# A change to a kernel

A Trainium2 kernel in Tile for eight cores. Each change is traced through the code before it is run; then its result is given, and at the end why.

## The inputs

From the reference program:

~~~python
D_MODEL = 1024
BATCH = 1
SEQ = 256
DEPTH = 2
GRID_W = 64
CTX_LEN = 256
EPS = 1e-6
ROPE_THETA = 10000.0
Q_BLOCK = 128
N_MOD = 6
CHUNK = 128
A_GROUPS = 4
A_WIDTH = 512
A_HEAD = A_WIDTH // A_GROUPS
B_WIDTH = 512
POOL_WINDOWS = (2, 4, 8, 16)
B_GROUP = B_WIDTH // len(POOL_WINDOWS)
AB_IN = 2 * A_WIDTH + B_WIDTH
AB_OUT = A_WIDTH + B_WIDTH
HEAD_DIM = 64
C_HEADS = 8
C_KV_HEADS = 2
C_Q = C_HEADS * HEAD_DIM
C_KV = C_KV_HEADS * HEAD_DIM
D_HEADS = 8
D_NOPE = 64
D_ROPE = 32
D_V = 64
Q_RANK = 384
KV_RANK = 256
OFF_KC = C_Q
OFF_VC = OFF_KC + C_KV
OFF_CQ = OFF_VC + C_KV
OFF_CKV = OFF_CQ + Q_RANK
OFF_KR = OFF_CKV + KV_RANK
CD_IN = OFF_KR + D_ROPE
CD_OUT = C_HEADS * HEAD_DIM + D_HEADS * D_V
D_FF = 2816
N_EXPERTS = 8
TOP_K = 2
D_FF_EXPERT = 2816
kernel_name = "hybrid_diffusion_prefix_trunk"
_drawn_inputs = setup_float32
def setup_float32(seed: int = 0) -> dict:
    key = jax.random.key(0)
    ks = iter(jax.random.split(key, 32))
    n_even = (DEPTH + 1) // 2
    n_odd = DEPTH // 2
    D = D_MODEL
    def nrm(shape, scale):
        return scale * jax.random.normal(next(ks), shape, jnp.float32)
    def gain(shape):
        return 1.0 + 0.1 * jax.random.normal(next(ks), shape, jnp.float32)
    return {
        "x": nrm((BATCH, SEQ, D), 1.0),
        "c": nrm((BATCH, D), 1.0),
        "ctx": nrm((BATCH, CTX_LEN, D), 1.0),
        "c_ctx": nrm((D,), 1.0),
        "ada_w": nrm((DEPTH, D, N_MOD * D), D ** -0.5),
        "ada_b": nrm((DEPTH, N_MOD * D), 0.02),
        "ab_w_in": nrm((n_even, D, AB_IN), D ** -0.5),
        "a_v_gain": gain((n_even, A_WIDTH)),
        "a_w_s": nrm((n_even, A_GROUPS, CHUNK, CHUNK), CHUNK ** -0.5),
        "a_b_s": gain((n_even, A_GROUPS, CHUNK)),
        "b_w_pool": nrm((n_even, len(POOL_WINDOWS), B_GROUP, B_GROUP), B_GROUP ** -0.5),
        "b_scale": gain((n_even, B_WIDTH)),
        "ab_w_out": nrm((n_even, AB_OUT, D), AB_OUT ** -0.5),
        "ffn_w_gate": nrm((n_even, D, D_FF), D ** -0.5),
        "ffn_w_up": nrm((n_even, D, D_FF), D ** -0.5),
        "ffn_w_down": nrm((n_even, D_FF, D), D_FF ** -0.5),
        "cd_w_in": nrm((n_odd, D, CD_IN), D ** -0.5),
        "c_q_gain": gain((n_odd, HEAD_DIM)),
        "c_k_gain": gain((n_odd, HEAD_DIM)),
        "d_cq_gain": gain((n_odd, Q_RANK)),
        "d_ckv_gain": gain((n_odd, KV_RANK)),
        "d_w_uq": nrm((n_odd, Q_RANK, D_HEADS * (D_NOPE + D_ROPE)), Q_RANK ** -0.5),
        "d_w_ukv": nrm((n_odd, KV_RANK, D_HEADS * (D_NOPE + D_V)), KV_RANK ** -0.5),
        "cd_w_out": nrm((n_odd, CD_OUT, D), CD_OUT ** -0.5),
        "moe_router": nrm((n_odd, D, N_EXPERTS), D ** -0.5),
        "moe_w_gate": nrm((n_odd, N_EXPERTS, D, D_FF_EXPERT), D ** -0.5),
        "moe_w_up": nrm((n_odd, N_EXPERTS, D, D_FF_EXPERT), D ** -0.5),
        "moe_w_down": nrm((n_odd, N_EXPERTS, D_FF_EXPERT, D), D_FF_EXPERT ** -0.5),
        "final_gain": gain((D,)),
    }
def setup_float32(seed=0):
    import zlib
    import numpy as np
    out = dict(_drawn_inputs(seed))
    spreads = {}
    factors = {'c_q_gain': 8.0, 'c_k_gain': 7.016, 'd_cq_gain': 3.794}
    for name, (base, spread) in spreads.items():
        noise = np.random.default_rng([zlib.crc32(name.encode()), seed]).standard_normal(out[name].shape)
        drawn = base * np.exp(spread * noise) if base else spread * noise
        out[name] = __import__('jax').numpy.asarray(drawn.astype(out[name].dtype))
    for name, factor in factors.items():
        out[name] = (out[name] * factor).astype(out[name].dtype)
    return out
def setup_inputs():
    return {k: jnp.asarray(v).astype(jnp.bfloat16) for k, v in setup_float32(0).items()}
~~~

## The kernel

This version passes the check below. Parts that the changes do not touch are left out, as marked.

~~~python
import numpy as np
import concourse.bass as bass
from concourse import mybir
BF = mybir.dt.bfloat16
F32 = mybir.dt.float32
H = mybir.dt.float16
I32 = mybir.dt.int32
ACT = mybir.ActivationFunctionType
OP = mybir.AluOpType
AX = mybir.AxisListType
G = [list(range(8))]
A8 = ("core_a", "core_b", "hbm")
EPS = 1e-6
NE = 8
FS = 352
MT = [(0, 128), (128, 128), (256, 96)]
MX = [0, 128, 224]
def input_shard_spec():
    return {
        "ada_w": (None, None, A8),
        "ada_b": (None, A8),
        "a_w_s": (None, None, ("core_b", "hbm"), None),
# ... lines 23 to 30 left out
def _pool_table():
    t = np.zeros((8, 96, 4, 64), np.float32)
    for r in range(8):
        s = min(max(32 * r - 8, 0), 208)
        for g, w in enumerate((2, 4, 8, 16)):
            for i in range(32):
                pos = 32 * r + i
# ... lines 38 to 42 left out
                for v in range(2):
                    t[r, 48 * v + pos - s, g, 32 * v + i] -= 1.0
    return t
def _rope(rot):
    ax = rot // 2
    t = np.arange(256)
    inv = 10000.0 ** (-np.arange(0, ax, 2, dtype=np.float32) / ax)
    ang = np.concatenate([(t // 64)[:, None] * inv, (t % 64)[:, None] * inv], -1).astype(np.float32)
    return np.cos(ang), np.sin(ang)
def _rope_table():
    out = np.zeros((8, 64, 192), np.float32)
    cc, sc = _rope(64)
    cd, sd = _rope(32)
    for r in range(8):
# ... lines 57 to 62 left out
        out[r, 32:, 128:160] = 1.0
    return out
def kernel(tc, ins, outs):
    nc = tc.nc
    V, S, T, P = nc.vector, nc.scalar, nc.tensor, nc.gpsimd
# ... lines 68 to 72 left out
    def sbpool(name, **kw):
        p = tc.sbuf_pool(name=name, bufs=1, **kw)
        es.append(p)
        return p.__enter__()
    wp = sbpool("wts")
    pers = sbpool("pers")
    cur = [pers]
    def phase(name):
        if cur[0] is not pers:
            es.pop().__exit__(None, None, None)
        cur[0] = sbpool(name, reuse_waits="tile") if name else pers
    psp = tc.psum_pool(name="ps", bufs=8)
    pp = psp.__enter__()
    def bank(dt=F32):
        return pp.tile([128, 512 if dt == F32 else 1024], dt, name="bank", tag="bank")
    PERS = set("cm zero iota1 iotaf eps dum xc s16a s16b vrow rtb gqk rtr ident triu onesD ones1 ct cth sil silf vec mine0 mine1 mt0 mt1 mods0 mods1 "
               "sc1_0 sc2_0 sc1_1 sc2_1 xT tmp sq hN rb h2 h1 rtf hb hm lg top nv0 ex".split())
    nrs = [0]
    def table(f, src=None):
        return S.activation(dum[:], eps[0:1, 0:1] if src is None else src, f, bias=eps[0:1, 0:1], scale=0.0)
    def rsq(dst, src, after=None):
        nrs[0] += 1
        t = at(list(dst.shape), F32, f"rsq{nrs[0]}")
        i = S.activation(t[:], src, ACT.Sqrt, bias=eps[0:dst.shape[0], 0:1])
        if after is not None:
            tc.add_manual_dep(i.ins, after.ins.name, NOSYNC, reason="table order")
        V.reciprocal(dst, t[:])
    def wt(shape, off, name, dt=BF):
        return wp.tile(shape, dt, name=name, tag=name, offset=off)
    def at(shape, dt, name, **kw):
        return (pers if name in PERS else cur[0]).tile(shape, dt, name=name, tag=name, **kw)
# ... lines 104 to 111 left out
    NOSYNC = mybir.DependencyInfo(mybir.DependencyClass.NoSync, mybir.DependencyReason.DATA)
    SYNC = mybir.DependencyInfo(mybir.DependencyClass.Sync, mybir.DependencyReason.DATA)
    gate = [None]
    depth = [2]
    def ldw(out, in_):
        i = ld(out=out, in_=in_)
        if gate[0] is not None:
            tc.add_manual_dep(i.ins, gate[0].ins.name, SYNC, reason="bulk load behind the exchange")
        if len(bulk) >= depth[0]:
            tc.add_manual_dep(i.ins, bulk[-depth[0]].ins.name, SYNC, reason="bulk load depth")
        bulk.append(i)
    def lds(out, in_):
        i = ld(out=out, in_=in_)
        tc.add_manual_dep(i.ins, bulk[-1].ins.name, NOSYNC, reason="small load behind the bulk load")
    xd, cd_ = ins["x"], ins["ctx"]
    vrow = at([96, 128], BF, "vrow")
    def lds2(out, in_):
        lds(out, in_)
    la = nc.scalar.dma_start
    GU = 11328
    DN = 6144
# ... lines 133 to 143 left out
    def kp(src):
        return src.rearrange("(k p) n -> p k n", p=128)
    ada = ins["ada_w"]
    cm = at([128, 256], H, "cm")
# ... lines 148 to 150 left out
    def rows(p):
        return nc.s_assert_within(32 * p - 8 + 8 * ((7 - p) // 7) - 8 * (p // 7), 0, 208), nc.s_assert_within(128 * (p // 4), 0, 128)
    def own(p):
        return nc.s_assert_within(8 - 8 * ((7 - p) // 7) + 8 * (p // 7), 0, 16)
    def vload(a, b, src, q=nc.sync.dma_start):
        q(out=vrow[a:b, :], in_=src.rearrange("(k p) -> k p", p=128))
# ... lines 157 to 165 left out
    for q, p, src, tt in chunks:
        q(out=tt[:], in_=src[0, bass.ds(rows(p)[1], 128), :])
    ldw(out=w_ada0[:, 4:8, :], in_=kp(ada[0, 512:1024, :]))
    for v, (q, p, src, tt) in enumerate(chunks):
        q(out=th[48 * v:48 * v + 48, :], in_=src[0, bass.ds(rows(p)[0], 48), :])
    win = ins["ab_w_in"]
    def ld_in(i):
        for h in range(2):
            ldw(out=w_in[i][:, 4 * h:4 * h + 4, :], in_=kp(win[0, 512 * h:512 * h + 512, 512 * i:512 * i + 512]))
    w_gu = [wt([128, 16 * FS], e * GU, f"w_gu{e}") for e in range(NE)]
    w_dn = [wt([128, 3, 1024], 8 * GU + e * DN, f"w_dn{e}") for e in range(NE)]
    def ld_down(dst, src):
        ldw(out=dst[:, 0:2, :], in_=src[0:256, :].rearrange("(m p) n -> p m n", p=128))
        ldw(out=dst[0:96, 2, :], in_=src[256:352, :])
    def ld_gu(es_, parts=(0, 1)):
        for e in es_:
            for a in parts:
                nm = ("moe_w_gate", "moe_w_up")[a]
                ldw(out=w_gu[e][:, 8 * FS * a:8 * FS * a + 8 * FS].rearrange("p (k n) -> p k n", k=8), in_=kp(ins[nm][0, e]))
    ld_in(1)
    idh = cm[:, 0:128]
    ident = at([128, 128], BF, "ident")
    V.tensor_copy(ident[:], cm[:, 0:128])
    triu = at([128, 128], BF, "triu")
    onesD = at([128, 128], BF, "onesD")
    V.memset(onesD[:], 1.0 / 1024)
    zero = at([128, 128], BF, "zero")
    V.memset(zero[:], 0.0)
    ones1 = at([128, 128], BF, "ones1")
    V.memset(ones1[:], 1.0)
    iota1 = at([128, 256], BF, "iota1")
    P.iota(iota1[:], [[1, 256]], base=1, channel_multiplier=0, allow_small_or_imprecise_dtypes=True)
    iotaf = at([128, 512], H, "iotaf")
    P.iota(iotaf[:], [[1, 512]], base=1, channel_multiplier=0, allow_small_or_imprecise_dtypes=True)
    vt_ps = bank(BF)
    T.transpose(vt_ps[:, 0:16], vrow[0:16, :], ident[0:16, 0:16])
# ... lines 202 to 217 left out
    V.tensor_copy(vec[:, 0:28], vr_ps[:, 0:28])
    vgain, bscale, fgain = vec[:, 32:36], vec[:, 36:40], vec[:, 40:48]
    def warm(n, after, bk_=None):
        ps = bank() if bk_ is None else bk_
        for i in range(n):
            m_ = T.matmul(ps[:], zero[:], iotaf[:], start=True, stop=True)
            tc.add_manual_dep(m_.ins, after.ins.name, SYNC, reason="clock keep-alive")
    mis = []
    def ada_mods(l, w):
        ps = bank()
        pv = ps[:, 0:24].rearrange("p (i v) -> p i v", v=4)
        T.matmul(ps[:, 0:24], zero[:], iotaf[:, 0:24], start=True, stop=False, skip_group_check=True)
        for k in range(8):
            for i in range(6):
                T.matmul(pv[:, i, :], w[:, k, 128 * i:128 * i + 128], sil[:, k, :], start=False, stop=(k == 7), skip_group_check=True)
        m = at([128, 6, 2], F32, f"mine{l}")
        t = at([128, 6, 2], F32, f"mt{l}")
        vb = vec[:, 16 + 6 * l:22 + 6 * l].unsqueeze(2).to_broadcast([128, 6, 2])
        V.tensor_add(t[:], pv[:, :, 2:4], vb)
        mi = V.tensor_add(m[:], pv[:, :, 0:2], t[:])
# ... lines 238 to 240 left out
        M = every[:].rearrange("p r (i v) -> p (r i) v", v=2)
# ... lines 242 to 244 left out
        V.tensor_scalar_add(sc2[:], M[:, 32:40, :], 1.0)
        return dict(sh1=M[:, 0:8, :], sc1=sc1, g1=M[:, 16:24, :], sh2=M[:, 24:32, :], sc2=sc2, g2=M[:, 40:48, :])
    def xchg(out, in_, src=None, **kw):
        with tc.collective(replica_groups=G, shared_outs=[out], sems=1) as cc:
            (recv,) = cc.sems
            inc = cc.remote_dma_broadcast_einops(out, in_, remote_sem=recv, **kw)
            gate[0] = src or cc.last_trigger
            cc.wait_inc(recv, inc, acquire=[out])
    def xchg2(outs_, ins_, src=None, **kw):
        with tc.collective(replica_groups=G, shared_outs=[o[:] for o in outs_], sems=2) as cc:
            incs = [cc.remote_dma_broadcast_einops(o[:], i, remote_sem=r, **kw) for o, i, r in zip(outs_, ins_, cc.sems)]
            gate[0] = src or cc.last_trigger
            for o, r, n in zip(outs_, cc.sems, incs):
                cc.wait_inc(r, n, acquire=[o[:]])
    def gather(out, in_, pat, src=None, **kw):
        xchg(out, in_, src, repeat=pat, **kw)
    def a2a(out, in_, src=None, pat="R p S f -> S p R f"):
        xchg(out, in_, src, rearrange=pat)
# ... lines 263 to 266 left out
    def msq(i):
        t, n = tiles[i]
        return S.activation(junk[0:n, :], t[0:n, :], ACT.Square, scale=1.0 / 32, accum_out=ms[0:n, i:i + 1])
    msq(0)
    msq(1)
# ... lines 272 to 294 left out
    def token_t(i):
# ... lines 296 to 298 left out
        tc.add_manual_dep(ti.ins, mis[0].ins.name, NOSYNC, reason="modulation vectors first")
        pst = bank(H)
        pv = pst[:].rearrange("p (k t) -> p k t", k=8)
        for k in range(8):
            T.transpose(pv[:, k, 0:n], tn[0:n, 128 * k:128 * k + 128], idh[0:n, 0:n])
        if i:
            S.copy(out=hCH[i][:], in_=pv[:, :, 0:n])
        else:
            V.tensor_copy(hCH[i][:], pv[:, :, 0:n])
    token_t(0)
# ... lines 309 to 321 left out
    def mod1(ap, k, v, eng):
        sc, sh = m0["sc1"][:, k, v:v + 1], m0["sh1"][:, k, v:v + 1]
        if eng == 2:
            P.tensor_scalar(ap, ap, sc, sh, OP.mult, OP.add)
        elif eng:
            S.activation(ap, ap, ACT.Identity, bias=sh, scale=sc)
        else:
            V.tensor_scalar(ap, ap, sc, sh, OP.mult, OP.add)
    for v in range(2):
# ... lines 331 to 346 left out
    for g in range(4):
        for k in range(8):
            T.matmul(pu[:, g, :], w_in[0][:, k, 128 * g:128 * g + 128], hH[:, k, :, bass.ds(oT_, 32)], start=(k == 0), stop=(k == 7), skip_group_check=True)
    ug = at([128, 4, 64], F32, "ug")
    ugi = S.activation(ug[:], pu, ACT.Gelu)
# ... lines 352 to 369 left out
    for g in range(4):
        T.matmul(ppv[:, g, :], zb[:, 128 * g:128 * g + 128], pt[:, g, :], start=True, stop=True, skip_group_check=True)
    pool_t = at([128, 4, 64], H, "pool_t")
    S.copy(out=pool_t[:], in_=ppv)
# ... lines 374 to 378 left out
    for g in range(4):
        for v in range(2):
            T.matmul(psv[:, g, v, :], vg[v][:, 128 * g:128 * g + 128], wsv[:, v, g, :], start=True, stop=True, skip_group_check=True)
    sb = at([128, 4, 2, 32], F32, "sb")
    for g in range(4):
        V.scalar_tensor_tensor(sb[:, g], psv[:, g], vgain[:, g:g + 1], bsb[:, g, :].unsqueeze(1).to_broadcast([128, 2, 32]), OP.mult, OP.add)
    V.tensor_mul(cat[:, 0:4, :], sb[:].rearrange("p g v t -> p g (v t)"), ug[:])
    psy = bank()
    pyv = psy[:, 0:256].rearrange("p (g t) -> p g t", g=4)
    for g in range(4):
        T.matmul(pyv[:, g, :], wpl[:, g, :], pool_t[:, g, :], start=True, stop=True, skip_group_check=True)
    V.tensor_mul(cat[:, 4:8, :], pyv, bscale.unsqueeze(2).to_broadcast([128, 4, 64]))
    tmp = at([128, 8, 64], F32, "tmp")
    def vb(a):
        return a.unsqueeze(3).to_broadcast([128, 8, 2, 32])
    def v4(a):
        return a.rearrange("p k (v t) -> p k v t", v=2)
    last = [None]
    sq = at([128, 8, 64], BF, "sq")
    hN = at([128, 8, 64], F32, "hN")
    xc = at([128, 8, 64], F32, "xc")
    rb = at([128, 64], F32, "rb")
    def resid(pss_, g, n=64, sc=None, st=None, np_=4, out=None, sh=None, wm=(0, 0)):
        st = bank() if st is None else st
        w = 8 // np_
        def bc(a, q):
            if n == 64:
                return a[:, q, :].unsqueeze(3).to_broadcast([128, q.stop - q.start, 2, 32])
            return a[:, q, 0:1].to_broadcast([128, q.stop - q.start, 32])
        def v4(a, q):
            return a[:, q, 0:n].rearrange("p k (v t) -> p k v t", v=2) if n == 64 else a[:, q, 0:n]
        for h in range(0, 8, w):
            q = slice(h, h + w)
            pv = pss_[h // 4][:, 0:4 * n].rearrange("p (k t) -> p k t", k=4)
            z = slice(h % 4, h % 4 + w)
            V.tensor_mul(v4(tmp, q), v4(pv, z), bc(g, q))
            last[0] = V.tensor_add(xT[:, q, 0:n], xT[:, q, 0:n], tmp[:, q, 0:n])
            si = S.activation(sq[:, q, 0:n], xT[:, q, 0:n], ACT.Square)
            for k in range(h, h + w):
                T.matmul(st[:, 0:n], onesD[:], sq[:, k, 0:n], start=(k == 0), stop=(k == 7))
            if wm[h // 4] and h % 4 == 4 - w:
                warm(wm[h // 4], si)
        V.tensor_mul(v4(xc, slice(0, 8)), v4(xT, slice(0, 8)), bc(sc, slice(0, 8)))
        rsq(rb[:, 0:n], st[:, 0:n])
        for h in (0, 4):
            q = slice(h, h + 4)
            last[0] = V.tensor_mul(hN[:, q, 0:n], xc[:, q, 0:n], rb[:, 0:n].unsqueeze(1).to_broadcast([128, 4, n]))
            if sh is not None:
                last[0] = V.tensor_add(v4(hN if out is None else out, q), v4(hN, q), bc(sh, q))
    pm2 = [bank(), bank()]
    for b_ in pm2:
        T.matmul(b_[:, 0:256], zero[:], iotaf[:, 0:256], start=True, stop=False, skip_group_check=True)
    for kh in (0, 4):
        for j in range(8):
            for k in range(kh, kh + 4):
                T.matmul(pm2[j // 4][:, 64 * (j % 4):64 * (j % 4) + 64], w_out[:, k, 128 * j:128 * j + 128], cat[:, k, :], start=False, stop=(k == 7), skip_group_check=True)
    h2 = at([128, 8, 64], H, "h2")
    resid(pm2, m0["g1"], 64, m0["sc2"], out=h2, sh=m0["sh2"], wm=(0, 9))
    table(ACT.Silu, rb[0:1, 0:1])
    warm(4, last[0])
    phase("ph_ffn")
    H2 = [at([128, 8, 256], H, f"H2{h}") for h in range(2)]
# ... lines 441 to 451 left out
    gqk = at([64, 4, 64], BF, "gqk")
    for i, nm in enumerate(("c_q_gain", "c_k_gain")):
        g = ins[nm][0:1, :].flatten().partition_broadcast(64)
        lds(gqk[:, 2 * i, :], g)
# ... lines 456 to 461 left out
    sg = at([128, 512], F32, "sg")
    for m, (o, n) in enumerate(MT):
        pg, pu_ = bank(), bank()
        for w, ps in ((w_fg, pg), (w_fu, pu_)):
# ... lines 466 to 469 left out
    table(ACT.Sqrt, fact[0:1, 2, 0:1])
    m1 = ada_mods(1, w_ada1)
    part = [at([128, 8, 4, 64], H, f"part{h}") for h in range(2)]
    fr = [at([128, 8, 256], H, f"fr{h}") for h in range(2)]
    psf = []
    for hf in range(2):
        for j in range(4 * hf, 4 * hf + 4):
            ps = bank()
            for m, (o, n) in enumerate(MT):
                T.matmul(ps[:], w_fd[0:n, m, 128 * j:128 * j + 128], fact[0:n, m, :], start=(m == 0), stop=(m == 2))
            src = ps[:].rearrange("p (s t) -> p s t", s=8)
            if j % 2:
                pi = S.copy(out=part[hf][:, :, j % 4, :], in_=src)
            else:
                V.tensor_copy(part[hf][:, :, j % 4, :], src)
    xchg2(fr, [p[:].rearrange("p s j t -> p s (j t)") for p in part], src=pi, rearrange="R p S f -> S p R f")
    co = ins["cd_w_out"][0]
    ldw(out=w_co[0:64, :, :], in_=co[0:512, :].rearrange("(r p) n -> p r n", p=64))
    ldw(out=w_co[64:128, :, :], in_=co[512:1024, :].rearrange("(r p) n -> p r n", p=64))
    ld_gu(range(0, 2))
    for hf in range(2):
        ps = bank()
        for r in range(8):
            T.matmul(ps[:, 0:256], idh, fr[hf][:, r, :], start=(r == 0), stop=(r == 7))
        psf.append(ps)
        if hf == 0:
            warm(3, pi)
    phase("ph_l1")
    tabs = at([64, 2, 10, 64], H, "tabs")
    for h0, hn, gi in ((0, 8, 0), (8, 2, 2)):
        for z in range(2):
            P.tensor_mul(tabs[:, z, h0:h0 + hn, :], rtb[:, 64 * z:64 * z + 64].unsqueeze(1).to_broadcast([64, hn, 64]),
                         gqk[:, gi + z, :].unsqueeze(1).to_broadcast([64, hn, 64]))
    vr3 = bank(BF)
    T.transpose(vr3[:, 0:13], vrow[64:77, :], ident[64:77, 64:77])
    V.tensor_copy(vec[:, 40:53], vr3[:, 0:13])
    h1 = at([128, 8, 64], H, "h1")
    resid(psf, m0["g2"], 64, m1["sc1"], np_=2, out=h1, sh=m1["sh1"], wm=(4, 6))
    rtf = at([128, 8, 8], F32, "rtf")
    ci = P.tensor_copy(rtf[:], rtr[:])
    tc.add_manual_dep(ci.ins, last[0].ins.name, NOSYNC, reason="late load")
    zp = []
    for a, b in ((1152, 1440), (768, 1152), (512, 768), (0, 512)):
        ps = bank()
        for k in range(8 if a else 4):
            T.matmul(ps[0:64, 0:b - a], h1[:, k, :], w_cd[:, k, a:b], start=(k == 0), stop=(k == 7))
        zp.append(ps)
# ... lines 517 to 532 left out
    def qk_norm(z, a, b):
        qi[0] = S.activation(sqz[:, a:b, :], z, ACT.Square, scale=0.125)
        V.tensor_reduce(st1[:, a:b], sqz[:, a:b], AX.X, OP.add)
        rsq(st1[:, a:b], st1[:, a:b])
        V.tensor_mul(zn[:, a:b], z, st1[:, a:b].unsqueeze(2).to_broadcast([64, b - a, 64]))
        V.tensor_mul(sqr[:, a:b, 0:32], zn[:, a:b, 32:64], tabs[:, 1, a:b, 0:32])
        V.tensor_mul(sqr[:, a:b, 32:64], zn[:, a:b, 0:32], tabs[:, 1, a:b, 32:64])
        V.tensor_mul(zn[:, a:b], zn[:, a:b], tabs[:, 0, a:b])
    qk_norm(zC[:, 0:128].rearrange("p (h d) -> p h d", d=64), 8, 10)
    P.tensor_add(pk[:, :, 64:128].rearrange("p (a b) d -> p a b d", a=2), zn[:, 8:10].unsqueeze(2).to_broadcast([64, 2, 4, 64]),
                 sqr[:, 8:10].unsqueeze(2).to_broadcast([64, 2, 4, 64]))
    pst = bank(H)
    pv = pst[:].rearrange("p (k t) -> p k t", k=16)
    for k in range(5):
        T.transpose(pv[:, k, :], cn[:, 128 * k:128 * k + 128], idh[0:64, 0:64])
    for k in range(4, 8):
        T.matmul(zD, h1[:, k, :], w_cd[:, k, 0:512], start=False, stop=(k == 7))
    cnT = at([128, 5, 64], H, "cnT")
    V.tensor_mul(cnT[:], pv[:, 0:5, :], vec[:, 48:53].unsqueeze(2).to_broadcast([128, 5, 64]))
    qd = []
    for a in range(2):
# ... lines 554 to 570 left out
    ci = S.copy(out=pk[:, :, 128:192].rearrange("p (a b) d -> p a b d", a=2),
           in_=zC[:, 128:256].rearrange("p (a d) -> p a d", a=2).unsqueeze(2).to_broadcast([64, 2, 4, 64]))
    tc.add_manual_dep(ci.ins, qi[0].ins.name, NOSYNC, reason="norms first")
    qr = at([64, 8, 2, 32], F32, "qr")
    qs = at([64, 8, 32], F32, "qs")
    def rt(a, b):
        return rtb[:, a:b].unsqueeze(1).to_broadcast([64, 8, b - a])
    for a in range(2):
        q4 = slice(4 * a, 4 * a + 4)
        S.copy(out=qs[:, q4], in_=qd[a][:, :, 64:96])
        S.copy(out=pk[:, q4, 192:256], in_=qd[a][:, :, 0:64])
    P.tensor_mul(qr[:, :, 0, 0:16], qs[:, :, 16:32], rt(160, 176))
    P.tensor_mul(qr[:, :, 0, 16:32], qs[:, :, 0:16], rt(176, 192))
    P.tensor_mul(qr[:, :, 1, :], qs[:], rt(128, 160))
    ri_ = V.tensor_add(pk[:, :, 256:288], qr[:, :, 0, :], qr[:, :, 1, :])
    tc.add_manual_dep(ri_.ins, ai.ins.name, NOSYNC, reason="last on the path")
    for a in range(2):
        q4 = slice(4 * a, 4 * a + 4)
        S.copy(out=pk[:, q4, 384:448], in_=kvp[a][:, :, 64:128])
        pi = S.copy(out=pk[:, q4, 288:352], in_=kvp[a][:, :, 0:64])
    rk = at([64, 8, 448], H, "rk")
    ti = table(ACT.Exp, pk[0:1, 7, 288:289])
    a2a(rk[:], pk[:], src=ri_)
    warm(8, pi)
    ld_gu([2, 3])
    ld_gu([4], [0])
    v2 = at([128, 4, 128], H, "v2")
    for i, vo in enumerate((128, 384)):
        for b in range(2):
            P.tensor_copy(v2[64 * b:64 * b + 64, :, 64 * i:64 * i + 64], rk[:].rearrange("p (c b) f -> p c b f", b=2)[:, :, b, vo:vo + 64])
    pq = bank(H)
    for r in range(8):
        T.transpose(pq[:, 64 * r:64 * r + 64], rk[:, r, 0:128], idh[0:64, 0:64])
    qT = [at([64, 256], H, "qT0"), at([96, 256], H, "qT1")]
    kT = [at([64, 512], H, "kT0"), at([96, 512], H, "kT1")]
    V.tensor_copy(qT[0][:].rearrange("p (r t) -> p r t", r=8), pq[0:64, 0:512].rearrange("p (r t) -> p r t", r=8)[:, :, 0:32])
    S.copy(out=kT[0][:], in_=pq[64:128, 0:512])
    pq, pk_ = bank(H), bank(H)
    for r in range(8):
        T.transpose(pq[0:96, 32 * r:32 * r + 32], rk[0:32, r, 192:288], idh[0:32, 0:32])
    for r in range(8):
        T.transpose(pk_[0:96, 64 * r:64 * r + 64], rk[:, r, 288:384], idh[0:64, 0:64])
    V.tensor_copy(qT[1][:], pq[0:96, 0:256])
    S.copy(out=kT[1][:], in_=pk_[0:96, 0:512])
    oT = at([128, 8, 32], H, "oT")
    mx = at([128, 4], F32, "mx")
    sm = at([128, 4], F32, "sm")
    pr = [at([128, 512], H, f"pr{c}") for c in range(4)]
    prT = [at([128, 4, 128], H, f"prT{c}") for c in range(4)]
    scs = []
    prev = [None]
    def score(c):
        i, b = c // 2, c % 2
        sc = (64, 96)[i] ** -0.5
        ps = bank()
        T.matmul(ps[:], qT[i][:, 128 * b:128 * b + 128], kT[i][:], start=True, stop=True)
        scs.append(ps)
        r_ = V.tensor_reduce(mx[:, c:c + 1], ps[:], AX.X, OP.max)
        if prev[0] is not None:
            tc.add_manual_dep(r_.ins, prev[0].ins.name, NOSYNC, reason="softmax order")
        m_ = prev[0] = V.tensor_scalar_mul(mx[:, c:c + 1], mx[:, c:c + 1], -sc)
        e_ = S.activation(pr[c][:], ps[:], ACT.Exp, bias=mx[:, c:c + 1], scale=sc, accum_out=sm[:, c:c + 1])
        return e_, m_
    e0, m1_ = score(0)
    e1, _ = score(1)
    score(2)
    score(3)
    pso = bank()
    for c in range(4):
        i, b = c // 2, c % 2
        V.reciprocal(sm[:, c:c + 1], sm[:, c:c + 1])
        V.tensor_scalar_mul(pr[c][:], pr[c][:], sm[:, c:c + 1])
        pt_ = bank(H)
        for r in range(4):
            T.transpose(pt_[:, 128 * r:128 * r + 128], pr[c][:, 128 * r:128 * r + 128], idh)
        if b:
            S.copy(out=prT[c][:].rearrange("p r q -> p (r q)"), in_=pt_[:, 0:512])
        else:
            V.tensor_copy(prT[c][:].rearrange("p r q -> p (r q)"), pt_[:, 0:512])
        for r in range(4):
            T.matmul(pso[64 * i:64 * i + 64, 128 * b:128 * b + 128], v2[:, r, 64 * i:64 * i + 64], prT[c][:, r, :], start=(r == 0), stop=(r == 3), skip_group_check=True)
        if b:
            oi = V.tensor_copy(oT[64 * i:64 * i + 64].rearrange("p r t -> p (r t)"), pso[64 * i:64 * i + 64, 0:256])
    ro = at([128, 8, 32], H, "ro")
    table(ACT.Sqrt, prT[3][0:1, 0, 0:1])
    a2a(ro[:], oT[:], src=oi)
    ld_gu([4], [1])
    ld_gu([5])
    pm2 = [bank(), bank()]
    for j in range(8):
        for r in range(8):
            T.matmul(pm2[j // 4][:, 32 * (j % 4):32 * (j % 4) + 32], w_co[:, r, 128 * j:128 * j + 128], ro[:, r, :], start=(r == 0), stop=(r == 7), skip_group_check=True)
    resid(pm2, m1["g1"], 32, m1["sc2"], sh=m1["sh2"])
    table(ACT.Exp, rb[0:1, 0:1])
    psl = bank()
    for k in range(8):
        T.matmul(psl[0:32, 0:8], hN[:, k, 0:32], rtf[:, k, :], start=(k == 0), stop=(k == 7))
    hb = at([128, 8, 32], H, "hb")
    S.copy(out=hb[:], in_=hN[:, :, 0:32])
    pst = bank(H)
    for k in range(8):
        T.transpose(pst[0:32, 128 * k:128 * k + 128], hb[:, k, :], idh)
    hm = at([32, 1032], H, "hm")
    S.copy(out=hm[:, 0:512], in_=pst[0:32, 0:512])
    S.copy(out=hm[:, 512:1024], in_=pst[0:32, 512:1024])
    lg = at([32, 8], F32, "lg")
    V.tensor_copy(lg[:], psl[0:32, 0:8])
    top = at([32, 8], F32, "top")
    V.max(top[:], lg[:])
    nv0 = at([32, 2], F32, "nv0")
    V.tensor_scalar_mul(nv0[:, 0:1], top[:, 0:1], -1.0)
    ex = at([32, 8], F32, "ex")
    S.activation(ex[:], lg[:], ACT.Exp, bias=nv0[:, 0:1])
    V.scalar_tensor_tensor(lg[:], lg[:], top[:, 1:2], ex[:], OP.is_ge, OP.mult)
    V.tensor_reduce(nv0[:, 1:2], lg[:], AX.X, OP.add)
    V.reciprocal(nv0[:, 1:2], nv0[:, 1:2])
    hi = V.tensor_scalar_mul(hm[:, 1024:1032], lg[:], nv0[:, 1:2])
    table(ACT.Silu, hm[0:1, 1024:1025])
    phase("ph_moe")
    hall = at([128, 2, 1032], H, "hall")
    gather(hall[:], hm[:], "R (p b) f -> S (R p) b f", sizes={"b": 2}, src=hi)
    depth[0] = 4
    def ld_dn(e):
        src = ins["moe_w_down"][0, e]
        ldw(out=w_dn[e][:, 0:2, :], in_=src[0:256, :].rearrange("(m p) n -> p m n", p=128))
        ldw(out=w_dn[e][:, 2, :], in_=src[224:352, :])
    for e in range(2):
        ld_dn(e)
    ld_gu([6])
    for e in range(2, 4):
        ld_dn(e)
    ld_gu([7])
    for e in range(4, 8):
        ld_dn(e)
    psp.__exit__(None, None, None)
    with tc.psum_pool(name="mps", bufs=1) as mp:
        bk = [mp.tile([128, 512], F32, name=f"bk{i}", tag=f"bk{i}") for i in range(8)]
        def half(i):
            return bk[i][:].rearrange("p (a n) -> p a n", a=2)
        sgm = [at([128, 256], F32, f"sgm{i}") for i in range(2)]
        for i in (2, 3):
            V.memset(bk[i][:], 0.0)
            P.memset(sgm[i - 2][:], 0.0)
        for i in (4, 5, 6, 7):
            T.matmul(bk[i][:], zero[:], iotaf[:], start=True, stop=True)
        mk = at([128, 2, 8], BF, "mk")
        V.tensor_scalar(mk[:], hall[:, :, 1024:1032], 0.0, None, OP.is_gt)
        rkp = bk[0][:, 0:24].rearrange("p (a e) -> p a e", a=3)
        T.matmul(rkp[:, 2, :], ones1[:], mk[:, 0, :], start=True, stop=False, skip_group_check=True)
        T.matmul(rkp[:, 2, :], ones1[:], mk[:, 1, :], start=False, stop=True, skip_group_check=True)
        T.matmul(rkp[:, 0, :], triu[:], mk[:, 0, :], start=True, stop=True, skip_group_check=True)
        T.matmul(rkp[:, 1, :], ones1[:], mk[:, 0, :], start=True, stop=False, skip_group_check=True)
        T.matmul(rkp[:, 1, :], triu[:], mk[:, 1, :], start=False, stop=True, skip_group_check=True)
        ri = at([1, 16], I32, "ri")
        V.tensor_scalar(ri[:, 0:8], rkp[0:1, 2, :], 1.0, 256.0, OP.max, OP.min)
        r1 = at([128, 2, 8], F32, "r1")
        V.scalar_tensor_tensor(r1[:], rkp[:, 0:2, :], 1.0, mk[:], OP.add, OP.mult)
        cnt = at([128, 8], F32, "cnt")
        cnti = V.tensor_copy(cnt[:], rkp[:, 2, :])
        smt = at([128, 4, 256], H, "smt")
        yc = [at([128, 2, 768], H, f"yc{i}") for i in range(4)]
        sub = tc.sbuf_pool(name="sub1", bufs=1, reuse_waits="tile")
        cur[0] = sub.__enter__()
        pe_t = [at([128, 2, 256], BF, f"pe{e}") for e in range(4)]
        mul = [None]
        yc0 = [None]
        def onehot(e):
            for b in range(2):
                i = V.tensor_scalar(pe_t[e % 4][:, b, :], iota1[:], r1[:, b, e:e + 1], None, OP.is_equal)
                if mul[0] is not None:
                    tc.add_manual_dep(i.ins, mul[0].ins.name, NOSYNC, reason="after the product")
        onehot(0)
        gt = at([128, 2, 8], F32, "gt")
        mkf = at([128, 2, 8], F32, "mkf")
        cum = at([128, 9], F32, "cum")
        V.memset(cum[:, 0:1], 0.0)
        one8 = at([128, 8], F32, "one8")
        V.memset(one8[:], 1.0)
        V.tensor_tensor_scan(cum[:, 1:9], one8[:], cnt[:], 0.0, OP.mult, OP.add)
        V.tensor_scalar_min(ri[:, 8:16], cum[0:1, 0:8], 512.0)
        onehot(1)
        why = "the counts are clamped to 1..256 and the starts to 0..512 just before the load"
        def vals(eng, a, b, hi):
            return nc.values_load_multi_w_load_instructions(ri[0:1, a:b], engines=[eng], min_val=1 if a == 0 else 0, max_val=hi,
                                                            skip_runtime_bounds_check_because=why)[1]
        ET = mybir.EngineType
        regs = {}
        for nm, eng, et in (("pe", T, ET.PE), ("act", S, ET.Activation), ("dve", V, ET.DVE)):
            ns = vals(et, 0, 8, 256)
            for h in (0, 4):
                pat = [[(1, v)] if nm == "pe" else [(1, v), (256, 2)] for v in ns[h:h + 4]]
                for z in range(0, 4, 4 if nm == "pe" else 2):
                    w = 4 if nm == "pe" else 2
                    eng.move_shape([eng.shape_register(h + z + q) for q in range(w)], pat[z:z + w])
            regs[nm] = [eng.shape_register(q) for q in range(8)]
            if nm == "act":
                for h in (0, 4):
                    eng.move_shape([eng.shape_register(8 + h + q) for q in range(4)], [[(1, v)] for v in ns[h:h + 4]])
                regs["act1"] = [eng.shape_register(8 + q) for q in range(8)]
        ost = vals(ET.DVE, 8, 16, 512) + vals(ET.Activation, 8, 16, 512)
        hg = [at([128, 8, 256], BF, f"hg{i}") for i in range(2)]
        fa = at([128, NE, 3, 256], BF, "fa")
        def gather_mm(e, j):
            pb = half(j % 2)
            for a in range(2):
                k = 2 * j + a
                for b in range(2):
                    T.matmul(pb[:, a, :].shape_from_register(regs["pe"][e]), hall[:, b, 128 * k:128 * k + 128],
                             pe_t[e % 4][:, b, :].shape_from_register(regs["pe"][e]), start=(b == 0), stop=(b == 1), skip_group_check=True)
            dst = hg[e % 2][:, 2 * j:2 * j + 2, :]
            if j < 3:
                S.activation(dst.shape_from_register(regs["act"][e]), pb.shape_from_register(regs["act"][e]), ACT.Copy)
            else:
                mul[0] = V.tensor_scalar(dst.shape_from_register(regs["dve"][e]), pb.shape_from_register(regs["dve"][e]), 1.0, None, OP.mult)
        def gu_mm(e, m):
            o = MX[m]
            pb = half(4 + m)
            for a in range(2):
                for k in range(8):
                    T.matmul(pb[:, a, :].shape_from_register(regs["pe"][e]), w_gu[e][:, (8 * a + k) * FS + o:(8 * a + k) * FS + o + 128],
                             hg[e % 2][:, k, :].shape_from_register(regs["pe"][e]), start=(k == 0), stop=(k == 7), skip_group_check=True)
            s_ = sgm[m % 2]
            S.activation(s_[:].shape_from_register(regs["act1"][e]), pb[:, 0, :].shape_from_register(regs["act1"][e]), ACT.Silu)
            mul[0] = V.tensor_mul(fa[:, e, m, :], s_[:], pb[:, 1, :])
            if m == 1 and yc0[0] is not None:
                tc.add_manual_dep(mul[0].ins, yc0[0].ins.name, NOSYNC, reason="bank first")
            if m == 2:
                V.memset(fa[0:32, e, 2, :], 0.0)
        nd = [0]
        def down_mm(e, i):
            pb = half((2, 3, 7)[nd[0] % 3])
            nd[0] += 1
            for a in range(2):
                j = 2 * i + a
                for m in range(3):
                    T.matmul(pb[:, a, :].shape_from_register(regs["pe"][e]), w_dn[e][:, m, 128 * j:128 * j + 128],
                             fa[:, e, m, :].shape_from_register(regs["pe"][e]), start=(m == 0), stop=(m == 2), skip_group_check=True)
            dst = yc[i][:, :, bass.ds(ost[8 * (i > 0) + e], 256)]
            if i:
                S.copy(out=dst, in_=pb)
            else:
                yc0[0] = V.tensor_copy(dst, pb)
        cp = at([128, 2, 8], F32, "cp")
        chi = at([128, 2, 4], F32, "chi")
        scm = at([128, 2, 512], H, "scm")
        scl = at([128, 512], H, "scl")
        for j in range(4):
            gather_mm(0, j)
        P.tensor_copy(gt[:], hall[:, :, 1024:1032])
        P.tensor_copy(mkf[:], mk[:])
        P.tensor_tensor(cp[:], r1[:], cum[:, 0:8].unsqueeze(1).to_broadcast([128, 2, 8]), OP.add)
        P.tensor_mul(cp[:], cp[:], mkf[:])
        def scatter_matrix(e):
            def after(i):
                tc.add_manual_dep(i.ins, mul[0].ins.name, NOSYNC, reason="after the product")
            if e == 1:
                after(V.tensor_reduce(chi[:, :, 0:1], cp[:], AX.X, OP.max))
                after(V.tensor_reduce(chi[:, :, 1:2], cp[:], AX.X, OP.add))
                after(V.tensor_reduce(chi[:, :, 3:4], gt[:], AX.X, OP.add))
                P.tensor_sub(chi[:, :, 1:2], chi[:, :, 1:2], chi[:, :, 0:1])
                after(V.tensor_tensor(cp[:], cp[:], chi[:, :, 0:1].to_broadcast([128, 2, 8]), OP.is_equal))
                P.tensor_mul(cp[:], cp[:], gt[:])
            if e == 2:
                after(V.tensor_reduce(chi[:, :, 2:3], cp[:], AX.X, OP.add))
                P.tensor_sub(chi[:, :, 3:4], chi[:, :, 3:4], chi[:, :, 2:3])
            b = (e - 2) % 2
            if e in (2, 3):
                P.tensor_scalar(scm[:, b, :], iotaf[:], chi[:, b, 0:1], chi[:, b, 2:3], OP.is_equal, OP.mult)
            if e in (4, 5):
                P.tensor_scalar(scl[:], iotaf[:], chi[:, b, 1:2], chi[:, b, 3:4], OP.is_equal, OP.mult)
                P.tensor_add(scm[:, b, :], scm[:, b, :], scl[:])
        for e in range(NE):
            more = e + 1 < NE
            gu_mm(e, 2)
            if e == NE - 1:
                b7 = bk[0][:].bitcast(H).rearrange("p (s t) -> p s t", s=4)
                for s in range(4):
                    for b in range(2):
                        T.transpose(b7[:, s, 128 * b:128 * b + 128], scm[:, b, 128 * s:128 * s + 128], idh)
                S.copy(out=smt[:, 0:2], in_=b7[:, 0:2])
                V.tensor_copy(smt[:, 2:4], b7[:, 2:4])
            if e >= 1:
                scatter_matrix(e)
            if more:
                gather_mm(e + 1, 0)
                gather_mm(e + 1, 1)
            gu_mm(e, 0)
            if e:
                down_mm(e - 1, 0)
                down_mm(e - 1, 1)
            gu_mm(e, 1)
            if more:
                gather_mm(e + 1, 2)
                gather_mm(e + 1, 3)
            if e + 2 < NE:
                onehot(e + 2)
            if e:
                down_mm(e - 1, 2)
                down_mm(e - 1, 3)
        ys = [wt([128, 4, 512], 2 * GU + 4096 * h, f"ys{h}", H) for h in range(2)]
        part2 = [wt([128, 8, 4, 32], 2 * GU + 8192 + 2048 * h, f"part2{h}", H) for h in range(2)]
        yr = [wt([128, 8, 128], 4 * GU + 2048 * h, f"yr{h}", H) for h in range(2)]
        def slots(hf, s, bi):
            pb = bk[bi][:].bitcast(H)[:, 512 * (s % 2):512 * (s % 2) + 512]
            for j in range(4):
                T.transpose(pb[:, 128 * j:128 * j + 128], yc[2 * hf + j // 2][:, j % 2, 128 * s:128 * s + 128], idh)
            if s % 2:
                S.copy(out=ys[hf][:, s, :], in_=pb)
            else:
                V.tensor_copy(ys[hf][:, s, :], pb)
        def scat(hf, j):
            return bk[(4, 5, 6, 1)[j]][:, 256 * hf:256 * hf + 256]
        def scatter(hf, ss):
            for j in range(4):
                for s in ss:
                    T.matmul(scat(hf, j), ys[hf][:, s, 128 * j:128 * j + 128], smt[:, s, :], start=False, stop=(s == 3), skip_group_check=True)
        for hf in range(2):
            slots(hf, 0, 0)
            slots(hf, 1, 0)
        for i in range(4):
            down_mm(NE - 1, i)
        for j in range(4):
            T.matmul(bk[(4, 5, 6, 1)[j]][:], zero[:], iotaf[:], start=True, stop=False, skip_group_check=True)
        for hf in range(2):
            scatter(hf, (0, 1))
        for hf in range(2):
            slots(hf, 2, (2, 7)[hf])
            slots(hf, 3, (2, 7)[hf])
            scatter(hf, (2, 3))
            for j in range(4):
                src = scat(hf, j).rearrange("p (b s t) -> p s t b", b=2, s=8)
                dst = part2[hf][:, :, j, :].rearrange("p s (t b) -> p s t b", b=2)
                if j % 2:
                    S.copy(out=dst, in_=src)
                else:
                    pi = V.tensor_copy(dst, src)
        xchg2(yr, [p[:].rearrange("p s j t -> p s (j t)") for p in part2], rearrange="R p S f -> S p R f")
        warm(5, pi, bk[3])
        for hf in range(2):
            for r in range(8):
                T.matmul(bk[(0, 2)[hf]][:, 0:128], idh, yr[hf][:, r, :], start=(r == 0), stop=(r == 7))
        table(ACT.Sqrt, part2[1][0:1, 0, 3, 0:1])
        resid([bk[0], bk[2]], m1["g2"], 32, fgain.unsqueeze(2), bk[7], np_=2)
        hmo = [at([32, 512], BF, f"hmo{h}") for h in range(2)]
        oall = [wt([32, 8, 512], 8192 * h, f"oall{h}") for h in range(2)]
        for hf in range(2):
            pb = bk[3 + hf][:]
            S.copy(out=hb[:, 4 * hf:4 * hf + 4, :], in_=hN[:, 4 * hf:4 * hf + 4, 0:32])
            pb = pb.bitcast(H)
            for k in range(4):
                T.transpose(pb[0:32, 128 * k:128 * k + 128], hb[:, 4 * hf + k, :], idh)
            if hf:
                V.tensor_copy(hmo[hf][:], pb[0:32, 0:512])
            else:
                S.copy(out=hmo[hf][:], in_=pb[0:32, 0:512])
        xchg2(oall, [h[:] for h in hmo], repeat="R p f -> S p R f")
        for hf, q in enumerate((nc.sync, nc.scalar)):
            q.dma_start(out=outs[0][0, :, 512 * hf:512 * hf + 512].rearrange("(r p) f -> p r f", r=8), in_=oall[hf][:])
        sub.__exit__(None, None, None)
    for p in reversed(es):
        p.__exit__(None, None, None)
~~~

## The check

Each version is built for the chip and then run in the instruction-level simulator with its race detector on. The run must end, and the outputs must be finite and agree with the reference within bounds. A version can fail by a data race, a semaphore race, a deadlock, NaN or inf, wrong values, a read of memory that it has not written, or a refusal by the build. The simulator fills memory that was never written with NaN and refuses most reads of bytes that still belong to an earlier tile. Tile gives a tile its slot at its first write; tiles of one tag take their slots in the order in which the code first writes them, while other ready work may be reordered; a deadlock over slots is found when the kernel is built. The race detector takes semaphore waits and drains, with what follows from them, as order. Queue order serves between TensorE's matmuls and transposes, except in the row-tile case below; on another engine it does not order a compute instruction's write after an earlier compute instruction's read, whatever the distance. It also counts as data races, when nothing orders them, two engines on one PSUM bank and 32-partition quadrant, reads included; two matmuls from different row tiles of one tiling mode into one bank and quadrant; and two Pool instructions in which different Q7 cores both read or both write the same 16 partitions, the cores being counted from each operand's start partition. A wait on an engine's compute instruction covers its earlier compute instructions. Most reads of SBUF or PSUM bytes last written under another tensor's name are refused, padding included.

## Change 1, to the kernel above

~~~diff
--- before.py
+++ after.py
@@ -797,8 +797,8 @@
             if m == 2:
                 V.memset(fa[0:32, e, 2, :], 0.0)
         nd = [0]
-        def down_mm(e, i):
-            pb = half((2, 3, 7)[nd[0] % 3])
+        def down_mm(e, i, bi=None):
+            pb = half((2, 3, 7)[nd[0] % 3] if bi is None else bi)
             nd[0] += 1
             for a in range(2):
                 j = 2 * i + a
@@ -879,38 +879,48 @@
             else:
                 V.tensor_copy(ys[hf][:, s, :], pb)
         def scat(hf, j):
-            return bk[(4, 5, 6, 1)[j]][:, 256 * hf:256 * hf + 256]
+            return bk[((4, 5), (2, 3))[hf][j // 2]][:, 256 * (j % 2):256 * (j % 2) + 256]
         def scatter(hf, ss):
             for j in range(4):
                 for s in ss:
                     T.matmul(scat(hf, j), ys[hf][:, s, 128 * j:128 * j + 128], smt[:, s, :], start=False, stop=(s == 3), skip_group_check=True)
-        for hf in range(2):
-            slots(hf, 0, 0)
-            slots(hf, 1, 0)
-        for i in range(4):
-            down_mm(NE - 1, i)
-        for j in range(4):
-            T.matmul(bk[(4, 5, 6, 1)[j]][:], zero[:], iotaf[:], start=True, stop=False, skip_group_check=True)
-        for hf in range(2):
-            scatter(hf, (0, 1))
-        for hf in range(2):
-            slots(hf, 2, (2, 7)[hf])
-            slots(hf, 3, (2, 7)[hf])
-            scatter(hf, (2, 3))
+        def clear(hf):
+            for bi in ((4, 5), (2, 3))[hf]:
+                T.matmul(bk[bi][:], zero[:], iotaf[:], start=True, stop=False, skip_group_check=True)
+        def pack(hf):
             for j in range(4):
                 src = scat(hf, j).rearrange("p (b s t) -> p s t b", b=2, s=8)
                 dst = part2[hf][:, :, j, :].rearrange("p s (t b) -> p s t b", b=2)
                 if j % 2:
                     S.copy(out=dst, in_=src)
                 else:
-                    pi = V.tensor_copy(dst, src)
+                    i = V.tensor_copy(dst, src)
+            return i
+        slots(0, 0, 3)
+        slots(0, 1, 3)
+        for i, bi in enumerate((1, 6, 0, 7)):
+            down_mm(NE - 1, i, bi)
+        clear(0)
+        scatter(0, (0, 1))
+        slots(0, 2, 1)
+        slots(0, 3, 1)
+        slots(1, 0, 6)
+        slots(1, 1, 6)
+        scatter(0, (2, 3))
+        pack(0)
+        clear(1)
+        scatter(1, (0, 1))
+        slots(1, 2, 0)
+        slots(1, 3, 0)
+        scatter(1, (2, 3))
+        pi = pack(1)
         xchg2(yr, [p[:].rearrange("p s j t -> p s (j t)") for p in part2], rearrange="R p S f -> S p R f")
-        warm(5, pi, bk[3])
+        warm(4, pi, bk[7])
         for hf in range(2):
             for r in range(8):
-                T.matmul(bk[(0, 2)[hf]][:, 0:128], idh, yr[hf][:, r, :], start=(r == 0), stop=(r == 7))
+                T.matmul(bk[(1, 6)[hf]][:, 0:128], idh, yr[hf][:, r, :], start=(r == 0), stop=(r == 7))
         table(ACT.Sqrt, part2[1][0:1, 0, 3, 0:1])
-        resid([bk[0], bk[2]], m1["g2"], 32, fgain.unsqueeze(2), bk[7], np_=2)
+        resid([bk[1], bk[6]], m1["g2"], 32, fgain.unsqueeze(2), bk[0], np_=2)
         hmo = [at([32, 512], BF, f"hmo{h}") for h in range(2)]
         oall = [wt([32, 8, 512], 8192 * h, f"oall{h}") for h in range(2)]
         for hf in range(2):
~~~

### Trace

1. Diff, in order.
- `down_mm` gains `bi`; `half(bi)` replaces the rotation over banks 2, 3, 7 when given.
- `scat` moves from banks 4, 5, 6, 1 (hf picks the half) to banks 4, 5 for hf 0 and 2, 3 for hf 1 (j picks bank and half).
- The four zeroing matmuls become `clear(hf)`, two banks per call; the evacuation becomes `pack(hf)`, returning its last V copy.
- The tail is reordered: slots(0,0) and (0,1) in bank 3; expert 7's products in banks 1, 6, 0, 7; hf 0's slots 2, 3 in bank 1; hf 1's slots 0, 1 in bank 6; hf 1's slots 2, 3 in bank 0.
- `warm` takes 4 matmuls in bank 7; the final sums use banks 1 and 6; the statistics of `resid` use bank 0.

2. Bank state at the tail. Calls of `down_mm` for experts 0..6 count nd 0..27. First trips: expert 0 takes 2, 3, 7, 2. A middle trip, expert 3 (nd 12..15): 2, 3, 7, 2. Last, expert 6 (nd 24..27): 2, 3, 7, 2. Bank 3 was last read by the copy of nd 25, so `slots(0, 0, 3)` follows that copy by a tracked dependency. Banks 4, 5, 6 hold expert 7's `gu_mm` results for m = 0, 1, 2, and bank 0 holds `b7`.

3. Is it legal to transpose slots 0 and 1 around expert 7? Expert 7 writes `yc` at `bass.ds(ost[...], 256)`. There are 256 tokens with two experts each, 512 rows in all, and expert 7 has at most 256, so its start is at least 256. Columns 0..255 are final before it. Half 0 reads them before and half 1 after; both read the same values. Slots 2 and 3 are read after all the products they need: `slots(0, 2, 1)` reads `yc[0]` and `yc[1]`, written by i = 0, 1; `slots(1, 2, 0)` reads `yc[2]` and `yc[3]`, written by i = 2, 3.

4. Accumulation bits in the new `scat`. `clear(0)` issues `start=True` over the full 512 columns of banks 4 and 5, setting every column's bit over zeros. Scatter then uses `start=False` everywhere. For hf 0: j=0 is bank 4 columns 0..255, j=1 bank 4 columns 256..511, j=2 and 3 bank 5. No further `start=True` lands in those banks before `pack(0)`. `clear(1)` touches 2 and 3 only, after bank 3's slot copies and bank 2's copy of nd 27. The Trainium skill's PSUM page says a start matmul clears only its own bank, so hf 0's sums are not disturbed.

5. Does expert 7's product in each new bank read only bytes that exist? Writes: `T.matmul(pb[:, a, :].shape_from_register(regs["pe"][e]), ...)` covers only n7 columns of each 256-column half. Reads: `yc0[0] = V.tensor_copy(dst, pb)` and `S.copy(out=dst, in_=pb)` take all 2 x 256 columns, with no shape register. Columns n7..255 of each half must therefore have been written earlier under that bank's own name.
- Bank 6 (i=1): the opening loop `for i in (4, 5, 6, 7)` wrote all 512 columns. Present.
- Bank 7 (i=3): the same loop. Present.
- Bank 0 (i=2): `b7` is 4 x 256 fp16 elements, 2048 bytes, the whole bank, written by the eight transposes just before. As fp32 those words have a finite fp16 in the high half, hence a finite number. Present.
- Bank 1 (i=0): see step 6.

6. All writers of bank 1 before `down_mm(7, 0, 1)`. The initialisation is `for i in (2, 3): V.memset(...)` and `for i in (4, 5, 6, 7): T.matmul(...)`: neither names bank 1. `rkp` is bank 0. `gather_mm` uses `half(j % 2)`, so j = 1 and j = 3 write bank 1, each through `regs["pe"][e]`, n_e columns per half. Expert 0 writes n0, expert 3 n3, expert 7 n7. The union is max(n_e) columns of each half. The evacuations of `gather_mm` carry `regs["act"]` or `regs["dve"]`, n_e wide, which is why no full initialisation was needed.

7. Did the former code ever read bank 1 in full? Its expert 7 products took nd 28..31, banks 3, 7, 2, 3, all initialised. Bank 1's first full read was of `scat(hf, 3)`, after the full-width zeroing matmul. That zeroing of bank 1 is now gone, and bank 1 gets a full-width V read first.

8. Can max(n_e) be 256? That would need one expert chosen by every token. The counts sum to 512 over 8 experts, an average of 64; with a random router and normally distributed tokens, an expert taking all 256 is not plausible. With a maximum near 100, about 150 columns in each half of bank 1 remain unwritten under the name `bk1`.

9. What lies in those columns? The earlier pool `ps` held tiles named `bank` over the 8 banks and was closed before `mps` opened. The bytes therefore belong to an earlier tile, or were never written. The read is refused in either case. That the stale columns go to `yc[0]` at 512 and above, where no slot reads, does not help: the copy itself touches them.

10. Remaining places. `slots(0, 2, 1)` and `slots(0, 3, 1)` write bank 1 as fp16 over columns 0..511 then 512..1023 and read each back in full. `slots(1, 0, 6)` comes after the bank-6 product's copy, by tracked order. `warm(4, pi, bk[7])` waits for `pi` and writes only. The final sums start afresh in banks 1 and 6, and statistics start at k = 0 in bank 0. `hmo` uses banks 3 and 4, after both packs. All operands stay V, S or TensorE on PSUM, none on Pool. Cross-engine use of one bank is serialised by dependency tracking, so no collision appears.

11. Weighing. Sums, bits and ordering hold. One fault stands: the full-width copy out of bank 1 after expert 7's first product reads columns that no instruction wrote under that tile. It does not depend on schedule, only on no expert taking all tokens, and comes before any output. The forecast is a refused read of unwritten or foreign PSUM bytes.

Verdict before the run: it reads memory that it has not written, or goes out of bounds (chance of passing: 4 in 100).

### Result

The version read memory that it had not written, or went out of bounds.

~~~text
concourse.bass_interp.WorkerFailure: Worker process crashed during simulation: 1 (exit code 1), 2 (exit code 1), 3 (exit code 1), 4 (exit code 1), 5 (exit code 1), 6 (exit code 1), 7 (exit code 1), 8 (exit code 1)
Worker 1 raised RuntimeError: Attempt to read data for psum tensor bk1_1517 (id: 72) accessed memory that's potentially conflicting with
- bank_1286 (line 87, id: 60)
(The other workers' errors are in this exception's `raised`, and on stderr.)
~~~

## Trying a fix

Steps 5 to 9 found this. In the message, bk1_1517 (id 72) is bank 1, read full width by expert 7's copy; bank_1286 (line 87, id 60) is a tile of the closed pool `ps`. Bank 1 needs a full-width write under its own name.

~~~diff
--- before.py
+++ after.py
@@ -712,5 +712,5 @@
             V.memset(bk[i][:], 0.0)
             P.memset(sgm[i - 2][:], 0.0)
-        for i in (4, 5, 6, 7):
+        for i in (1, 4, 5, 6, 7):
             T.matmul(bk[i][:], zero[:], iotaf[:], start=True, stop=True)
         mk = at([128, 2, 8], BF, "mk")
~~~

The opening matmul gives all 512 columns of `bk1` finite zeros before the first gather. Later starts clear bits, not data, so expert 7's copy reads only bytes written under that name. Its surplus columns land at 512 and above in `yc[0]`, which no slot reads. Banks 0, 6 and 7 are already full. The added matmul adds one dependency on the old bank's release and no space. The remaining risk is a hidden fault in the reordered tail. Chance of passing: 90 in 100.

The patched version passed the check.

The pass confirms that one full-width write of bank 1 under its own name is enough, and no second fault shows. It does not show what the surplus columns hold; the patched version was not run on a chip. The read bytes are now defined, so this cures the fault that the check reports. It keeps the whole change and costs one opening matmul. Bank 0 still rests on the transposes into `b7`, which fill it.

## Why change 1 failed

The rule comes from the check text: most reads of SBUF or PSUM bytes last written under another tensor's name are refused. Before the change, the full-width `zero` matmul preceded bank 1's first full read.

On a chip (not run) the code points to no harm. Expert 7's rows end at 512, so columns n7 to 255 land in `yc[0]` from 512 on, while `slots` reads only 0 to 511. Only the checker objects.

The trace in hindsight. Steps 5 to 7 decided it and hold: the full-width copy, the list of bank 1's writers and the recounted old rotation, nd 28 to 31 giving 3, 7, 2, 3. Step 9 names two cases, with "the read is refused in either case": bytes that belong to an earlier tile, and bytes that were never written. The message settles which case this is: an earlier tile's. Step 8's "a maximum near 100" and "about 150 columns" are guesses about the routing; the result shows only that some columns stayed unwritten. Step 9's point that the extra columns reach `yc[0]` "at 512 and above" also answers the chip question, which the trace did not put. The trace named no second fault, and the pass of the patched version shows none.

To carry over. When a change moves a product written at a register-held width into another PSUM bank but evacuates it at full width, list every write to that bank under its present tile's name that comes before the evacuation, and check that together they cover all that the evacuation reads.
